# A change to a kernel

A Trainium2 kernel in raw Bass. Each change is traced through the code before it is run; then its result is given, and at the end why.

## The reference

~~~python
import jax, jax.numpy as jnp
from jax import lax
import numpy as np
D_MODEL = 1024
BATCH = 1
SEQ = 1024
DEPTH = 2
N_MIXERS = 2
N_CONV_LAYERS = (DEPTH + 1) // 2
N_GLA_LAYERS = DEPTH // 2
PLE_DIM = 256
CONV_WIDTH = 31
GLA_HEADS = 4
GLA_QK = D_MODEL // 2
GLA_V = D_MODEL
GLA_DK = GLA_QK // GLA_HEADS
GLA_DV = GLA_V // GLA_HEADS
GLA_GATE_RANK = 16
GLA_GATE_TAU = 16.0
GLA_CHUNK = 64
GLA_IN = 2 * GLA_QK + 2 * GLA_V + GLA_GATE_RANK
FFN_HIDDEN = 2816
FFN_CONV_WIDTH = 3
EPS_RMS = 1e-6
EPS_LN = 1e-5
kernel_name = 'hybrid_conformer_gla_convffn'
def rms_norm(x, g):
    xf = x.astype(jnp.float32)
    y = xf * lax.rsqrt(jnp.mean(xf * xf, axis=-1, keepdims=True) + EPS_RMS)
    return (y * g.astype(jnp.float32)).astype(x.dtype)
def layer_norm(x, g, b):
    xf = x.astype(jnp.float32)
    mu = jnp.mean(xf, axis=-1, keepdims=True)
    xc = xf - mu
    y = xc * lax.rsqrt(jnp.mean(xc * xc, axis=-1, keepdims=True) + EPS_LN)
    return (y * g.astype(jnp.float32) + b.astype(jnp.float32)).astype(x.dtype)
def causal_dwconv(x, w, b):
    k_w, c = w.shape
    y = lax.conv_general_dilated(
        x, w[:, None, :].astype(x.dtype), window_strides=(1,), padding=[(k_w - 1, 0)],
        dimension_numbers=('NWC', 'WIO', 'NWC'), feature_group_count=c)
    return y + b.astype(x.dtype)
def conformer_conv(h, w_pw1, b_pw1, w_dw, b_dw, ln_g, ln_b, w_pw2, b_pw2):
    u = h @ w_pw1 + b_pw1
    a, gt = jnp.split(u, 2, axis=-1)
    u = a * jax.nn.sigmoid(gt)
    u = causal_dwconv(u, w_dw, b_dw)
    u = jax.nn.silu(layer_norm(u, ln_g, ln_b))
    return u @ w_pw2 + b_pw2
def gla(h, w_in, w_gate_up, b_gate, g_norm, w_out):
    bsz, seq, _ = h.shape
    n_chunks = seq // GLA_CHUNK
    proj = h @ w_in
    q, k, v, r, z_lr = jnp.split(
        proj, [GLA_QK, 2 * GLA_QK, 2 * GLA_QK + GLA_V, 2 * GLA_QK + 2 * GLA_V], axis=-1)
    logit = (z_lr @ w_gate_up + b_gate).astype(jnp.float32)
    log_a = jax.nn.log_sigmoid(logit) / GLA_GATE_TAU
    def to_chunks(t, d):
        t = t.astype(jnp.float32).reshape(bsz, n_chunks, GLA_CHUNK, GLA_HEADS, d)
        return t.transpose(0, 3, 1, 2, 4)
    qc = to_chunks(q, GLA_DK) * (GLA_DK ** -0.5)
    kc = to_chunks(k, GLA_DK)
    vc = to_chunks(v, GLA_DV)
    bcum = jnp.cumsum(to_chunks(log_a, GLA_DK), axis=3)
    b_last = bcum[..., -1:, :]
    q_e = qc * jnp.exp(bcum)
    k_i = kc * jnp.exp(-bcum)
    k_d = kc * jnp.exp(b_last - bcum)
    scores = jnp.einsum('bhncd,bhnsd->bhncs', q_e, k_i)
    causal = jnp.tril(jnp.ones((GLA_CHUNK, GLA_CHUNK), dtype=bool))
    scores = jnp.where(causal, scores, 0.0)
    o_intra = jnp.einsum('bhncs,bhnsv->bhncv', scores, vc)
    decay = jnp.exp(b_last[..., 0, :])
    xs = (jnp.moveaxis(q_e, 2, 0), jnp.moveaxis(k_d, 2, 0), jnp.moveaxis(vc, 2, 0), jnp.moveaxis(decay, 2, 0))
    def step(state, inp):
        qe_c, kd_c, v_c, dec_c = inp
        o_c = jnp.einsum('bhcd,bhdv->bhcv', qe_c, state)
        state = state * dec_c[..., None] + jnp.einsum('bhcd,bhcv->bhdv', kd_c, v_c)
        return state, o_c
    s0 = jnp.zeros((bsz, GLA_HEADS, GLA_DK, GLA_DV), jnp.float32)
    _, o_inter = lax.scan(step, s0, xs)
    o = o_intra + jnp.moveaxis(o_inter, 0, 2)
    o = o.transpose(0, 2, 3, 1, 4).reshape(bsz, seq, GLA_HEADS, GLA_DV)
    o = o * lax.rsqrt(jnp.mean(o * o, axis=-1, keepdims=True) + EPS_RMS)
    o = o * g_norm.astype(jnp.float32).reshape(GLA_HEADS, GLA_DV)
    o = o.reshape(bsz, seq, GLA_V).astype(h.dtype) * jax.nn.silu(r)
    return o @ w_out
def conv_ffn(h, w_up, w_dw, b_dw, w_down):
    u = h @ w_up
    u = causal_dwconv(u, w_dw, b_dw)
    a, b = jnp.split(u, 2, axis=-1)
    return (jax.nn.silu(a) * b) @ w_down
def setup_inputs(seed: int = 0) -> dict:
    key = jax.random.key(seed)
    ks = iter(jax.random.split(key, 32))
    f32 = jnp.float32
    def nrm(shape, scale):
        return jax.random.normal(next(ks), shape, f32) * scale
    def gain(shape):
        return 1.0 + nrm(shape, 0.01)
    out_scale = (2.0 * DEPTH) ** -0.5
    return {
        'x': jax.random.normal(next(ks), (BATCH, SEQ, D_MODEL), f32),
        'p': jax.random.normal(next(ks), (DEPTH, BATCH, SEQ, PLE_DIM), f32),
        'norm_mix': gain((DEPTH, D_MODEL)),
        'norm_ffn': gain((DEPTH, D_MODEL)),
        'ple_norm': gain((DEPTH, D_MODEL)),
        'ple_proj': nrm((DEPTH, PLE_DIM, D_MODEL), PLE_DIM ** -0.5 * out_scale),
        'ple_gate': nrm((DEPTH, D_MODEL, D_MODEL), D_MODEL ** -0.5),
        'ffn_up': nrm((DEPTH, D_MODEL, 2 * FFN_HIDDEN), D_MODEL ** -0.5),
        'ffn_dw': nrm((DEPTH, FFN_CONV_WIDTH, 2 * FFN_HIDDEN), FFN_CONV_WIDTH ** -0.5),
        'ffn_dw_b': nrm((DEPTH, 2 * FFN_HIDDEN), 0.01),
        'ffn_down': nrm((DEPTH, FFN_HIDDEN, D_MODEL), FFN_HIDDEN ** -0.5 * out_scale),
        'cv_pw1': nrm((N_CONV_LAYERS, D_MODEL, 2 * D_MODEL), D_MODEL ** -0.5),
        'cv_pw1_b': nrm((N_CONV_LAYERS, 2 * D_MODEL), 0.01),
        'cv_dw': nrm((N_CONV_LAYERS, CONV_WIDTH, D_MODEL), CONV_WIDTH ** -0.5),
        'cv_dw_b': nrm((N_CONV_LAYERS, D_MODEL), 0.01),
        'cv_ln_g': gain((N_CONV_LAYERS, D_MODEL)),
        'cv_ln_b': nrm((N_CONV_LAYERS, D_MODEL), 0.01),
        'cv_pw2': nrm((N_CONV_LAYERS, D_MODEL, D_MODEL), D_MODEL ** -0.5 * out_scale),
        'cv_pw2_b': nrm((N_CONV_LAYERS, D_MODEL), 0.01),
        'gla_in': nrm((N_GLA_LAYERS, D_MODEL, GLA_IN), D_MODEL ** -0.5),
        'gla_gate_up': nrm((N_GLA_LAYERS, GLA_GATE_RANK, GLA_QK), GLA_GATE_RANK ** -0.5),
        'gla_gate_b': nrm((N_GLA_LAYERS, GLA_QK), 0.1),
        'gla_norm': gain((N_GLA_LAYERS, GLA_V)),
        'gla_out': nrm((N_GLA_LAYERS, GLA_V, D_MODEL), GLA_V ** -0.5 * out_scale),
        'final_norm': gain((D_MODEL,)),
    }
def reference(x, p, norm_mix, norm_ffn, ple_norm, ple_proj, ple_gate, ffn_up, ffn_dw, ffn_dw_b,
              ffn_down, cv_pw1, cv_pw1_b, cv_dw, cv_dw_b, cv_ln_g, cv_ln_b, cv_pw2, cv_pw2_b,
              gla_in, gla_gate_up, gla_gate_b, gla_norm, gla_out, final_norm):
    h = x
    for i in range(DEPTH):
        j = i // N_MIXERS
        hn = rms_norm(h, norm_mix[i])
        if i % N_MIXERS == 0:
            mix = conformer_conv(hn, cv_pw1[j], cv_pw1_b[j], cv_dw[j], cv_dw_b[j],
                                 cv_ln_g[j], cv_ln_b[j], cv_pw2[j], cv_pw2_b[j])
        else:
            mix = gla(hn, gla_in[j], gla_gate_up[j], gla_gate_b[j], gla_norm[j], gla_out[j])
        h = h + mix
        h = h + conv_ffn(rms_norm(h, norm_ffn[i]), ffn_up[i], ffn_dw[i], ffn_dw_b[i], ffn_down[i])
        e = p[i] @ ple_proj[i]
        gate = jax.nn.sigmoid(rms_norm(h, ple_norm[i]) @ ple_gate[i])
        h = h + gate * e
    return rms_norm(h, final_norm)
_drawn_inputs = setup_inputs
def setup_inputs(seed=0):
    import zlib
    import numpy as np
    out = dict(_drawn_inputs(seed))
    spreads = {}
    factors = {'norm_mix': 8.0,
     'norm_ffn': 8.0,
     'ple_norm': 64.0,
     'ffn_dw_b': 8.0,
     'cv_pw1_b': 8.0,
     'cv_dw_b': 8.0,
     'cv_ln_g': 8.0,
     'cv_ln_b': 8.0,
     'cv_pw2_b': 5.223,
     'gla_gate_b': 5.007,
     'gla_norm': 56.626,
     'final_norm': 32.498,
     'ple_gate': 2.878}
    for name, (base, spread) in spreads.items():
        noise = np.random.default_rng([zlib.crc32(name.encode()), seed]).standard_normal(out[name].shape)
        drawn = base * np.exp(spread * noise) if base else spread * noise
        out[name] = __import__('jax').numpy.asarray(drawn.astype(out[name].dtype))
    for name, factor in factors.items():
        out[name] = (out[name] * factor).astype(out[name].dtype)
    return out
~~~

## The kernel

This version passes the check below. Parts that the changes do not touch are left out, as marked.

~~~python
from contextlib import ExitStack
import concourse.bass as bass
from concourse import mybir
F32 = mybir.dt.float32
F32R = mybir.dt.float32r
U32 = mybir.dt.uint32
ALU = mybir.AluOpType
ACT = mybir.ActivationFunctionType
ds = bass.ds
D, S, HID = 1024, 1024, 2816
P = 128
HALF = 512
CT = D // P
FT = HID // P
TAPS = 31
N_PE, N_POOL = 5, 10
HEADS, CHUNK = 4, 64
NCH = S // CHUNK
RANK = 16
TAU = 16.0
EPS_RMS, EPS_LN = 1e-6, 1e-5
GROUP = 6
FFN_GROUPS = [GROUP, GROUP, GROUP, FT - 3 * GROUP]
def param_columns():
    at, cols = {}, 0
# ... lines 26 to 29 left out
        at[name] = cols
# ... lines 31 to 34 left out
    def add(name, blocks, kt, evacuated=True):
# ... lines 36 to 54 left out
def trunk(nc, xT, pT, w_pw1, w_pw2, w_up, w_down, w_emb, w_gate, w_in, w_z, w_gate_up, w_out, params, ident_in,
# ... lines 56 to 59 left out
    def first_block(name):
        return PLAN[name][0]
    def pairs_of(name):
        return PLAN[name][1] // 2
    def kt_of(name):
        return PLAN[name][2]
    def first_evac(name):
        return PLAN[name][3]
    def kt_after(name):
        i = names.index(name) + 1
        return kt_of(names[i]) if i < len(names) else 0
    FILL = {n: i for i, n in enumerate(["mix0", "conv", "ffn0", "ple0", "mix1", "gla", "ffn1", "ple1"])}
# ... lines 72 to 75 left out
    h_spill = nc.dram_tensor("h_spill", (P, CT, S), F32).ap()
    r_spill = nc.dram_tensor("r_spill", (CT, P, S), F32).ap()
    KB = 1024
    base = (nc.sbuf_base + 63) // 64 * 64
    cursor = [base]
    def place(name, shape, dt, offset=None):
        size = 4
        for n in shape[1:]:
            size *= n
        if offset is None:
            offset = cursor[0]
            cursor[0] = offset + (size + 31) // 32 * 32
        return nc.alloc_sbuf_tensor_at(name, list(shape), dt, offset=offset), offset
    h, h_at = place("h", [P, CT, S], F32)
    act_hi, ah_at = place("act_hi", [P, CT, S], F32R)
    act_lo, al_at = place("act_lo", [P, CT, S], F32R)
    gat, g_at = place("gat", [P, GROUP, 2, S], F32R)
    TW = S + 32
    tmp, t_at = place("tmp", [P, 6, TW], F32)
    rs, _ = place("rs", [P, S], F32)
    raw = [place(f"raw{j}", [P, CT * P], F32)[0] for j in range(2)]
    whi = [place(f"whi{j}", [P, CT * P], F32R)[0] for j in range(2)]
    wlo = [place(f"wlo{j}", [P, CT * P], F32R)[0] for j in range(2)]
# ... lines 99 to 105 stand in the diff
    y = place("conv_y", [P, CT, S], F32, g_at)[0]
    gate_up = place("gate_up", [RANK, HEADS * P], F32, diag_at)[0]
    z_raw = place("z_raw", [P, CT * RANK], F32, diag_at + 2 * KB)[0]
    dec = place("dec", [P, HEADS, NCH], F32, diag_at + 3 * KB)[0]
    prod = place("prod", [P, 3, S], F32, g_at + 32 * KB)[0]
    pool_acc = place("pool_acc", [P, S], F32, g_at + 44 * KB)[0]
    u_hi = place("u_hi", [P, TW], F32R, t_at + TW * 4)[0]
    u_lo = place("u_lo", [P, TW], F32R, t_at + 4 * TW * 4)[0]
    emb = place("emb", [P, CT, S], F32, g_at)[0]
    ple = place("ple", [P, 2, 2 * S], F32R, g_at + 32 * KB)[0]
    ple_raw = place("ple_raw", [P, 2 * S], F32, t_at + 2 * TW * 4)[0]
    z_hi = place("z_hi", [P, CT, P], F32R, t_at + 2 * TW * 4)[0]
    z_lo = place("z_lo", [P, CT, P], F32R, t_at + 3 * TW * 4)[0]
    qe = place("qe", [P, HEADS, S], F32, g_at)[0]
    ki = place("ki", [P, HEADS, S], F32, g_at + 16 * KB)[0]
# ... lines 121 to 132 stand in the diff
    def T(i, lo=0, hi=S):
        return tmp[:, i, lo:hi]
    def row(x, m, lo=0, hi=S):
        return x[:, ds(m, 1), lo:hi].rearrange("p a b -> p (a b)")
    def col(name, m):
        return prm[:, ds(COL[name] + m, 1)]
    with ExitStack() as ctx:
        def sem(name):
            return ctx.enter_context(nc.semaphore(name))
        consts_in = sem("consts_in")
        x_in = [sem(f"x_in{c}") for c in range(CT)]
        raw_in = [sem("raw_in0"), sem("raw_in1")]
        w_hi, w_lo = sem("w_hi"), sem("w_lo")
        mm_done = sem("mm_done")
        evac_done = sem("evac_done")
        act_hi_ready, act_ready = sem("act_hi_ready"), sem("act_ready")
        acc_done, sq_done = sem("acc_done"), sem("sq_done")
        stat_mm, var_done, std_done, rs_ready = sem("stat_mm"), sem("var_done"), sem("std_done"), sem("rs_ready")
        tap0_a, tap0_b, taps, silu_a = sem("tap0_a"), sem("tap0_b"), sem("taps"), sem("silu_a")
        gat_hi_ready, gat_ready = sem("gat_hi_ready"), sem("gat_ready")
        glu_gate, glu, conv_tap0, conv_tap = sem("glu_gate"), sem("glu"), sem("conv_tap0"), sem("conv_tap")
        centred, scaled, conv_silu, pads = sem("centred"), sem("scaled"), sem("conv_silu"), sem("pads")
        product, pool_tap, u_hi_ready, u_ready, diag_ready, conv_mm, conv_sum = (sem(n) for n in (
            "product", "pool_tap", "u_hi_ready", "u_ready", "diag_ready", "conv_mm", "conv_sum"))
        dw_ready, mean_ready, csq_done, var_mm = sem("dw_ready"), sem("mean_ready"), sem("csq_done"), sem("var_mm")
        ple_in, ple_hi, ple_lo = sem("ple_in"), sem("ple_hi"), sem("ple_lo")
        emb_mm, emb_done = sem("emb_mm"), sem("emb_done")
        gate_sig, gate_mul, h_gated = sem("gate_sig"), sem("gate_mul"), sem("h_gated")
        scan_in, z_zero, z_hi_ready, z_ready, z_mm, z_done = (sem(n) for n in (
            "scan_in", "z_zero", "z_hi_ready", "z_ready", "z_mm", "z_done"))
# ... lines 163 to 173 stand in the diff
        def _(sp):
            def load(t, j, src):
                if not isinstance(t, int) or t >= 2:
                    sp.wait_ge(w_lo, t - 1)
                n = src.shape[-1]
                sp.dma_start(raw[j][:, 0:n], src).then_inc(raw_in[j], 16)
            def phase(name, even, odd, between=None):
                t0 = first_block(name)
                if between:
                    load(t0, 0, even(0))
                    load(t0 + 1, 1, odd(0))
                    between()
                with sp.Fori(1 if between else 0, pairs_of(name)) as i:
                    load(t0 + 2 * i, 0, even(i))
                    load(t0 + 2 * i + 1, 1, odd(i))
            def at(w, m, lo=0, hi=None):
                return w[ds(m, 1), :, lo:hi if hi is not None else w.shape[2]].rearrange("a p n -> p (a n)")
            def channel_mixer(layer):
                first = 0
                for b, pairs in enumerate(FFN_GROUPS):
                    phase(f"up{layer}{b}", lambda i, f=first: at(w_up[layer], f + i),
                          lambda i, f=first: at(w_up[layer], FT + f + i))
                    lo, hi = first * P, (first + pairs) * P
# ... lines 197 to 282 left out
        def _(pe):
            def products(out, kt, w, x, before_k=None):
                last = None
                for k in range(kt):
                    if before_k is not None:
                        before_k(k)
                    (wh, wl), (xh, xl) = w(k), x(k)
                    steps = [(wh, xh, 0), (wh, xh, 1), (wh, xl, 0), (wh, xl, 1), (wl, xh, 0), (wl, xh, 1)]
                    for n, (a, b, half) in enumerate(steps):
                        cols = slice(half * HALF, (half + 1) * HALF)
                        last = nc.tensor.matmul(out[:, cols], a, b[:, cols], start=(k == 0 and n < 2),
                                                stop=(k == kt - 1 and n >= 4))
                return last
            def slot(j):
# ... lines 297 to 307 stand in the diff
                        wh, wl = slot(j)(k)
                        steps = [(wh, xh, 0), (wh, xh, 1), (wh, xl, 0), (wh, xl, 1), (wl, xh, 0), (wl, xh, 1)]
                        for n, (a, b, half) in enumerate(steps):
                            cols = slice(half * HALF, (half + 1) * HALF)
                            last = nc.tensor.matmul(psum[j][:, cols], a, b[:, cols], start=(k == 0 and n < 2),
                                                    stop=(k == CT - 1 and n >= 4))
                        if k == CT - 1:
                            last.then_inc(mm_done, 1)
            def stream_block(name, i, j, x, before_k=None):
                t = first_block(name) + 2 * i + j
                v = first_evac(name) + 2 * i + j
                pe.wait_ge(w_lo, t + 1)
                if not isinstance(v, int) or v >= 2:
                    pe.wait_ge(evac_done, v - 1)
# ... lines 322 to 330 stand in the diff
                with pe.Fori(1, pairs_of(name)) as i:
                    for j in range(2):
                        stream_block(name, i, j, act)
            def column_sums(name):
                pe.wait_ge(acc_done, (CT + 1) * (STAT[name] + 1))
                for half in range(2):
                    cols = slice(half * HALF, (half + 1) * HALF)
                    last = nc.tensor.matmul(PX[:, cols], ones[:, :], T(5)[:, cols], start=True, stop=True)
                last.then_inc(stat_mm, 1)
            def channel_mixer(layer):
# ... lines 341 to 350 left out
                for n in range(CT):
# ... lines 352 to 356 left out
                    last = products(psum[2 + n % 2], 2,
# ... lines 358 to 369 left out
            def conv(m):
# ... lines 371 to 374 left out
                for n, tap in enumerate(PE_TAPS):
                    steps = [(0, u_hi, 0), (0, u_hi, 1), (0, u_lo, 0), (0, u_lo, 1), (1, u_hi, 0), (1, u_hi, 1)]
                    for k, (part, u, half) in enumerate(steps):
                        last = nc.tensor.matmul(PY[:, half * HALF:(half + 1) * HALF], diag[:, n, part, :],
# ... lines 379 to 391 left out
            for m in range(CT):
                pe.wait_ge(csq_done, m + 1)
                for half in range(2):
                    cols = slice(half * HALF, (half + 1) * HALF)
                    last = nc.tensor.matmul(PY[:, cols], ones[:, :], T(3 * (m % 2))[:, cols], start=(m == 0),
# ... lines 397 to 406 left out
            for hd, out in enumerate([PX, PY, psum[0], psum[1]]):
                if hd == 2:
                    pe.wait_ge(evac_done, first_evac("kq"))
                for half in range(2):
                    cols = slice(half * HALF, (half + 1) * HALF)
                    last = nc.tensor.matmul(out[:, cols], gate_up[:, hd * P:(hd + 1) * P], tmp[0:RANK, 5, cols],
# ... lines 413 to 416 left out
            with pe.Fori(0, pairs_of("v")) as i:
                for j in range(2):
                    stream_block("v", i, j, act)
                for j in range(2):
                    pe.wait_ge(evac_done, first_evac("v") + 2 * i + j + 1)
                    pe.wait_ge(v_done, 2 * i + 1)
                    for st in range(8):
                        last = nc.tensor.transpose(psum[2 + j][:, st * P:(st + 1) * P], T(j)[:, st * P:(st + 1) * P],
                                                   ident[:, :])
                    last.then_inc(vt_mm, 1)
            pe.wait_ge(kq_done, 3 * HEADS)
            for n in range(4):
                pe.wait_ge(v_done, CT + 1) if n < 2 else pe.wait_ge(kd_done, 2 * (n - 1))
                for a in range(2):
                    for hd in range(HEADS):
                        s0 = (2 * n + a) * P
# ... lines 433 to 495 stand in the diff
        def _(act):
            def weight_high(t, j, kt):
                if kt == 0:
                    return
                if isinstance(t, int):
                    fills = t // 2 + 1
                    if t >= 2:
                        act.wait_ge(mm_done, t - 1)
                    act.wait_ge(raw_in[j], 16 * fills)
                nc.scalar.activation(whi[j][:, 0:kt * P], raw[j][:, 0:kt * P], ACT.Copy).then_inc(w_hi, 1)
            def ahead(name, i, j, kt):
                if kt == 0:
                    return
                t0 = first_block(name)
                act.wait_ge(mm_done, t0 + 2 * i + j + 1)
                act.wait_ge(raw_in[j], 16 * (t0 // 2 + i + 2))
                nc.scalar.activation(whi[j][:, 0:kt * P], raw[j][:, 0:kt * P], ACT.Copy).then_inc(w_hi, 1)
            def loop(name, body):
                n = pairs_of(name)
                with act.Fori(0, n - 1) as i:
                    body(i, kt_of(name))
                body(n - 1, kt_after(name))
# ... lines 518 to 529 left out
            def channel_mixer(layer, ready, value):
                fill_high(f"ffn{layer}", f"g_ffn{layer}", ready, value, first_block(f"up{layer}0"))
                root(f"ffn{layer}")
                q0, w, bias = layer * FT, f"ffn_dw{layer}", f"ffn_b{layer}"
# ... lines 534 to 646 left out
            def h_phase(name, stat):
                def body(i, kt):
                    for j in range(2):
                        ahead(name, i, j, kt)
                        square(stat, 2 * i + j, evac_done, first_evac(name) + 2 * i + j + 1)
                loop(name, body)
# ... lines 653 to 678 left out
            act.wait_ge(h_out, 16)
            def v(i, kt):
                ahead("v", i, 0, kt)
                ahead("v", i, 1, kt)
                for j in range(2):
                    act.wait_ge(vt_mm, 2 * i + j + 2)
                    nc.scalar.activation(v_nat[:, :, ds((2 * i + j) * P, P)],
                                         psum[2 + j][:, :].rearrange("p (a b) -> p a b", a=8), ACT.Copy).then_inc(v_done, 1)
            loop("v", v)
            for n in range(4):
                act.wait_ge(kdt_mm, n + 1)
# ... lines 690 to 723 stand in the diff
        @block.vector
        def _(dve):
            dv = nc.vector
            def zero_acc(stat):
                dv.memset(T(5), 0.0).then_inc(acc_done, 1)
            def accumulate(stat, m, n_squares):
                dve.wait_ge(sq_done, n_squares + m + 1)
                dve.wait_ge(acc_done, (CT + 1) * STAT[stat] + m + 1)
                dv.tensor_tensor(T(5), T(5), T(4), ALU.add).then_inc(acc_done, 1)
            def squares_before(stat):
# ... lines 734 to 751 left out
            def evacuate(name, i, j, out, scalar=None):
                v = first_evac(name) + 2 * i + j
                dve.wait_ge(mm_done, first_block(name) + 2 * i + j + 1)
                if scalar is None:
                    dv.tensor_tensor(out, psum[j][:, :], rs[:, :], ALU.mult).then_inc(evac_done, 1)
                else:
                    dv.scalar_tensor_tensor(out, psum[j][:, :], scalar, rs[:, :], ALU.mult, ALU.mult).then_inc(evac_done, 1)
                return v + 1
# ... lines 760 to 879 left out
            dv.tensor_scalar(T(2), PX[:, :], 1.0 / D, None, ALU.mult).then_inc(mean_ready, 1)
            dve.wait_ge(mean_ready, 1)
            with dve.Fori(0, CT) as m:
                dv.tensor_tensor(row(y, m), row(y, m), T(2), ALU.subtract).then_inc(centred, 1)
            dve.wait_ge(var_mm, CT)
            dv.tensor_scalar(rs[:, :], PY[:, :], 1.0 / D, EPS_LN, ALU.mult, ALU.add).then_inc(var_done, 1)
            inverse("var")
            dve.wait_ge(centred, CT)
# ... lines 888 to 898 stand in the diff
                                                    ALU.add).then_inc(evac_done, 1)
# ... lines 900 to 905 stand in the diff
            dve.wait_ge(z_mm, 1)
            dv.tensor_tensor(tmp[0:RANK, 5, 0:S], PX[0:RANK, :], rs[0:RANK, :], ALU.mult).then_inc(z_done, 1)
            for hd, src in enumerate([PX, PY, psum[0], psum[1]]):
                dve.wait_ge(logit_mm, hd + 1)
                dv.tensor_scalar(T(hd), src[:, :], col("gate_b", hd), None, ALU.add).then_inc(logit_done, 1)
            dve.wait_ge(logit_done, HEADS)
            dve.wait_ge(scan_in, 16)
            with dve.Fori(0, HEADS) as hd:
                a0, d0 = 6 * hd, 4 * hd + 1
                lt = tmp[:, ds(hd, 1), 0:S].rearrange("p a b -> p (a b)")
# ... lines 916 to 928 left out
                dve.wait_ge(evac_done, v)
                dv.tensor_tensor(row(ki, hd), row(ki, hd), lt, ALU.mult).then_inc(kq_done, 1)
                dv.tensor_tensor(row(kd, hd), row(kd, hd), lt, ALU.mult).then_inc(kq_done, 1)
                dve.wait_ge(kq_done, 3 * hd + 2)
                v = evacuate("kq", hd, 1, lt, float(P) ** -0.5)
                dve.wait_ge(evac_done, v)
                dve.wait_ge(gate_dve, d0 + 4)
                dv.tensor_tensor(row(qe, hd), row(qe, hd), lt, ALU.mult).then_inc(kq_done, 1)
            dve.wait_ge(kq_done, 3 * HEADS)
            with dve.Fori(0, CT // 2) as i:
# ... lines 939 to 952 stand in the diff
            dve.wait_ge(consts_in, 96)
            def mask_scores(n2):
# ... lines 955 to 974 stand in the diff
                    else:
# ... lines 976 to 1009 stand in the diff
            for m in range(2):
                dv.scalar_tensor_tensor(T(m), h[:, m, :], col("g_final", m), rs[:, :], ALU.mult, ALU.mult).then_inc(final_done, 1)
            with dve.Fori(1, CT // 2) as i:
                for j in range(2):
                    dve.wait_ge(out_done[j], 16 * i)
                    dv.scalar_tensor_tensor(T(j), row(h, 2 * i + j), col("g_final", 2 * i + j), rs[:, :], ALU.mult,
                                            ALU.mult).then_inc(final_done, 1)
def kernel(**inputs):
# ... lines 1018 to 1024 left out
    def cols(v):
# ... lines 1026 to 1035 left out
    arrays = {
# ... lines 1037 to 1040 left out
        "w_up": np.stack([blocks(w) for w in a["ffn_up"]]),
        "w_down": np.stack([blocks(w) for w in a["ffn_down"]]),
        "w_emb": np.ascontiguousarray(a["ple_proj"].reshape(2, 2, P, 2, 4 * P).transpose(0, 3, 2, 1, 4)).reshape(2, 2, P, CT * P),
        "w_gate": np.stack([blocks(w) for w in a["ple_gate"]]),
        "w_in": blocks(np.ascontiguousarray(g_in[:, :n_qkvr])),
        "w_z": np.ascontiguousarray(g_in[:, n_qkvr:].reshape(CT, P, RANK).transpose(1, 0, 2)).reshape(P, CT * RANK),
        "w_gate_up": np.ascontiguousarray(a["gla_gate_up"][0]),
        "w_out": blocks(a["gla_out"][0]),
        "params": np.ascontiguousarray(np.concatenate([cols(v) for v in parts], axis=1)),
# ... lines 1050 to 1057 stand in the diff
    out = nc.dram_tensor("outT", (CT, P, S), F32, kind="ExternalOutput").ap()
    trunk(nc, *args, out)
    r = run_bass_kernel_spmd(nc, [arrays], core_ids=[0])
    return np.ascontiguousarray(np.asarray(r.results[0]["outT"]).reshape(D, S).T).reshape(1, S, D)
~~~

## The check

Each version is built for the chip and then run in the instruction-level simulator with its race detector on. The run must end, and the outputs must be finite and agree with the reference within bounds. A version can fail by a data race, a semaphore race, a deadlock, NaN or inf, wrong values, a read of memory that it has not written, or a refusal by the build. The simulator fills memory that was never written with NaN and refuses most reads of bytes that still belong to an earlier tile.

## Change 1, to the kernel above

~~~diff
--- before.py
+++ after.py
@@ -99,7 +99,7 @@
     prm, _ = place("prm", [P, NCOL], F32)
     ident, _ = place("ident", [P, P], F32)
     ones, _ = place("ones", [P, P], F32)
-    causal, _ = place("causal", [P, HEADS * CHUNK], U32)
+    causal, _ = place("causal", [P, P], U32)
     diag, diag_at = place("diag", [P, N_PE, 2, P], F32R)
     dw_hi, _ = place("dw_hi", [P, N_PE * CT], F32R)
     dw_lo, _ = place("dw_lo", [P, N_PE * CT], F32)
@@ -121,12 +121,12 @@
     kd = place("kd", [P, HEADS, S], F32, g_at + 32 * KB)[0]
     v_nat = place("v_nat", [P, CT, D], F32, h_at)[0]
     kd_nat = [place("kd_nat0", [P, 8, 256], F32, t_at)[0], place("kd_nat1", [P, 8, 256], F32, t_at + 4 * TW * 4)[0]]
-    oT = place("oT", [P, CT, S], F32, ah_at)[0]
-    state = place("state", [P, 2, HEADS, 256], F32, al_at)[0]
-    scT = place("scT", [P, 2, HEADS * CHUNK], F32, al_at + 8 * KB)[0]
+    state = place("state", [P, 2, HEADS, 256], F32, g_at + 32 * KB)[0]
+    scT = place("scT", [P, 2, HEADS * P], F32, g_at + 40 * KB)[0]
+    o_junk = place("o_junk", [P, HEADS, 256], F32, g_at + 44 * KB)[0]
     r_in = place("r_in", [P, CT, S], F32, g_at)[0]
-    o_sq = place("o_sq", [P, 2, S], F32, g_at + 32 * KB)[0]
-    o_ss = place("o_ss", [P, S], F32, g_at + 40 * KB)[0]
+    o_ss, o_var, o_rstd = (place(n, [P, CT, HEADS], F32, diag_at + 3 * KB + 512 + 128 * i)[0]
+                           for i, n in enumerate(["o_ss", "o_var", "o_rstd"]))
     assert cursor[0] <= nc.sbuf_usable_end, (cursor[0], nc.sbuf_usable_end)
     psum = [nc.alloc_psum_tensor(f"psum{i}", [P, S], F32) for i in range(4)]
     PX, PY = psum[2], psum[3]
@@ -163,11 +163,12 @@
         logit_mm, logit_done, gate_act, gate_dve, kq_done = (sem(n) for n in (
             "logit_mm", "logit_done", "gate_act", "gate_dve", "kq_done"))
         vt_mm, v_done, kdt_mm, kd_done = sem("vt_mm"), sem("v_done"), sem("kdt_mm"), sem("kd_done")
-        r_silu, r_out, h_out, h_in, r_back = sem("r_silu"), [sem("r_out0"), sem("r_out1")], sem("h_out"), sem("h_in"), sem("r_back")
+        r_silu, r_out, h_out = sem("r_silu"), [sem("r_out0"), sem("r_out1")], sem("h_out")
+        h_in, r_back = [sem(f"h_in{n}") for n in range(3)], [sem(f"r_back{n}") for n in range(3)]
         sc_zero, sc_mm, sc_done, u_mm, state_done, o_mm, o_done = (sem(n) for n in (
             "sc_zero", "sc_mm", "sc_done", "u_mm", "state_done", "o_mm", "o_done"))
-        osq_done, oss_done, ovar_mm, ovar_done, ostd_done, ors_ready, o_scaled, o_gated = (sem(n) for n in (
-            "osq_done", "oss_done", "ovar_mm", "ovar_done", "ostd_done", "ors_ready", "o_scaled", "o_gated"))
+        oss_done, ovar_done, ostd_done, ors_ready, o_scaled, ot_mm, o_gated = (sem(n) for n in (
+            "oss_done", "ovar_done", "ostd_done", "ors_ready", "o_scaled", "ot_mm", "o_gated"))
         final_done, out_done = sem("final_done"), [sem("out_done0"), sem("out_done1")]
         block = ctx.enter_context(nc.Block())
         @block.sync
@@ -297,11 +298,13 @@
                 return lambda k: (whi[j][:, k * P:(k + 1) * P], wlo[j][:, k * P:(k + 1) * P])
             def act(k):
                 return act_hi[:, k, :], act_lo[:, k, :]
-            def first_pair(name, fill):
+            def first_pair(name, fill, before_k=None):
                 pe.wait_ge(w_lo, first_block(name) + 2)
                 if first_evac(name):
                     pe.wait_ge(evac_done, first_evac(name))
                 for k in range(CT):
+                    if before_k:
+                        before_k(k)
                     pe.wait_ge(act_ready, CT * FILL[fill] + k + 1)
                     xh, xl = act(k)
                     for j in range(2):
@@ -322,9 +325,9 @@
                 products(psum[j], kt_of(name), slot(j), x, before_k).then_inc(mm_done, 1)
             def act_filled(fill):
                 return lambda k: pe.wait_ge(act_ready, CT * FILL[fill] + k + 1)
-            def phase(name, fill):
+            def phase(name, fill, before_k=None):
                 if fill:
-                    first_pair(name, fill)
+                    first_pair(name, fill, before_k)
                 else:
                     stream_block(name, 0, 0, act)
                     stream_block(name, 0, 1, act)
@@ -433,63 +436,85 @@
                         last = nc.tensor.transpose(psum[2 + n % 2][:, (4 * a + hd) * P:(4 * a + hd + 1) * P],
                                                    kd[:, hd, s0:s0 + P], ident[:, :])
                 last.then_inc(kdt_mm, 1)
-            phase("r", None)
             def scores(n2):
-                pe.wait_ge(kd_done, 8)
                 if n2 >= 2:
                     pe.wait_ge(sc_done, n2 - 1)
-                for j in range(2):
-                    c0 = (2 * n2 + j) * CHUNK
-                    for hd in range(HEADS):
-                        o0 = (n2 % 2) * HALF + hd * CHUNK
-                        last = nc.tensor.matmul(PY[j * CHUNK:(j + 1) * CHUNK, o0:o0 + CHUNK], ki[:, hd, c0:c0 + CHUNK],
-                                                qe[:, hd, c0:c0 + CHUNK], start=True, stop=True)
+                for hd in range(HEADS):
+                    c0 = (n2 % 2) * HALF + hd * P
+                    last = nc.tensor.matmul(psum[1][:, c0:c0 + P], ki[:, hd, n2 * P:(n2 + 1) * P],
+                                            qe[:, hd, n2 * P:(n2 + 1) * P], start=True, stop=True)
                 last.then_inc(sc_mm, 1)
             def update(n):
-                if n == NCH - 1:
-                    return
-                if n < 2:
-                    pe.wait_ge(evac_done, first_evac("out"))
-                else:
-                    pe.wait_ge(state_done, n - 1)
+                if n >= 1:
+                    pe.wait_ge(state_done, n)
                 lo, hi = (n % 2) * CHUNK, (n % 2 + 1) * CHUNK
                 for hd in range(HEADS):
-                    last = nc.tensor.matmul(psum[n % 2][:, hd * 256:(hd + 1) * 256],
+                    last = nc.tensor.matmul(PY[:, hd * 256:(hd + 1) * 256],
                                             kd_nat[hd // 2][lo:hi, n // 2, (hd % 2) * P:(hd % 2 + 1) * P],
                                             v_nat[lo:hi, n // 2, hd * 256:(hd + 1) * 256], start=True, stop=True)
                 last.then_inc(u_mm, 1)
-            def outputs(n):
+            def intra(n2):
+                pe.wait_ge(sc_done, n2 + 1)
+                if n2 >= 1:
+                    pe.wait_ge(o_done, n2)
+                for hd in range(HEADS):
+                    c0 = hd * P
+                    last = nc.tensor.matmul(PX[:, hd * 256:(hd + 1) * 256], scT[:, n2 % 2, c0:c0 + P],
+                                            v_nat[:, n2, hd * 256:(hd + 1) * 256], start=(hd % 2 == 0), stop=False,
+                                            skip_group_check=True)
+                return last
+            def inter(n):
+                pe.wait_ge(state_done, n)
                 lo, hi = (n % 2) * CHUNK, (n % 2 + 1) * CHUNK
-                if n >= 1:
-                    pe.wait_ge(state_done, n)
-                if n >= 2:
-                    pe.wait_ge(o_done, n - 1)
-                pe.wait_ge(sc_done, n // 2 + 1)
-                for c in range(CT):
-                    hd = c // 2
-                    out = PX[:, (n % 2) * HALF + c * CHUNK:(n % 2) * HALF + (c + 1) * CHUNK]
-                    if n >= 1:
-                        nc.tensor.matmul(out, state[:, n % 2, hd, (c % 2) * P:(c % 2 + 1) * P],
-                                         qe[:, hd, n * CHUNK:(n + 1) * CHUNK], start=True, stop=False)
-                    last = nc.tensor.matmul(out, v_nat[lo:hi, n // 2, c * P:(c + 1) * P],
-                                            scT[lo:hi, n // 2 % 2, hd * CHUNK:(hd + 1) * CHUNK],
-                                            start=(n == 0), stop=True)
+                for hd in range(HEADS):
+                    last = nc.tensor.matmul(PX[lo:hi, hd * 256:(hd + 1) * 256], qe[:, hd, n * CHUNK:(n + 1) * CHUNK],
+                                            state[:, n % 2, hd, :], start=False, stop=(n % 2 == 1),
+                                            skip_group_check=True)
+                return last
+            def r_half(m, part):
+                if part == 0:
+                    pe.wait_ge(w_lo, first_block("r") + m + 1)
+                    pe.wait_ge(evac_done, first_evac("r") + m)
+                j = m % 2
+                for k in range(part * CT // 2, (part + 1) * CT // 2):
+                    (wh, wl), (xh, xl) = slot(j)(k), act(k)
+                    steps = [(wh, xh, 0), (wh, xh, 1), (wh, xl, 0), (wh, xl, 1), (wl, xh, 0), (wl, xh, 1)]
+                    for n, (a, b, half) in enumerate(steps):
+                        cols = slice(half * HALF, (half + 1) * HALF)
+                        last = nc.tensor.matmul(psum[0][:, cols], a, b[:, cols], start=(k == 0 and n < 2),
+                                                stop=(k == CT - 1 and n >= 4))
+                if part == 1:
+                    last.then_inc(mm_done, 1)
+            pe.wait_ge(evac_done, first_evac("r"))
+            pe.wait_ge(kd_done, 8)
+            scores(0)
+            for n2 in range(CT):
+                update(2 * n2)
+                if n2 + 1 < CT:
+                    scores(n2 + 1)
+                last = intra(n2)
+                if n2 > 0:
+                    last = inter(2 * n2)
                 last.then_inc(o_mm, 1)
-            scores(0)
-            for n2 in range(NCH // 2):
-                update(2 * n2)
-                if n2 + 1 < NCH // 2:
-                    scores(n2 + 1)
-                outputs(2 * n2)
-                update(2 * n2 + 1)
-                outputs(2 * n2 + 1)
-            for hd in range(HEADS):
-                pe.wait_ge(oss_done, hd + 1)
-                for half in range(2):
-                    cols = slice(half * HALF, (half + 1) * HALF)
-                    last = nc.tensor.matmul(PX[:, cols], ones[:, :], o_ss[:, cols], start=True, stop=True)
-                last.then_inc(ovar_mm, 1)
-            phase("out", "gla")
+                r_half(n2, 0)
+                if n2 + 1 < CT:
+                    update(2 * n2 + 1)
+                inter(2 * n2 + 1).then_inc(o_mm, 1)
+                r_half(n2, 1)
+            def transpose_outputs(c):
+                if c >= 2:
+                    pe.wait_ge(o_gated, c - 1)
+                elif c == 0:
+                    pe.wait_ge(o_done, CT)
+                for st in range(CT):
+                    if c == 0:
+                        pe.wait_ge(o_scaled, st + 1)
+                    last = nc.tensor.transpose(psum[2 + c % 2][:, st * P:(st + 1) * P], v_nat[:, st, c * P:(c + 1) * P],
+                                               ident[:, :])
+                last.then_inc(ot_mm, 1)
+            transpose_outputs(0)
+            transpose_outputs(1)
+            phase("out", "gla", lambda k: transpose_outputs(k + 1) if 1 <= k < CT - 1 else None)
             channel_mixer(1)
             column_sums("final")
         @block.scalar
@@ -690,34 +715,42 @@
                 for g in range(2):
                     src = psum[2 + n % 2][:, :].rearrange("p (a g b) -> p a g b", a=2, g=2)[:, :, g, :]
                     nc.scalar.activation(kd_nat[g][:, 2 * n:2 * n + 2, :], src, ACT.Copy).then_inc(kd_done, 1)
-            def r(i, kt):
-                for j in range(2):
-                    m = 2 * i + j
-                    ahead("r", i, j, kt)
-                    act.wait_ge(evac_done, first_evac("r") + m + 1)
-                    nc.scalar.activation(T(2 + j), T(2 + j), ACT.Silu).then_inc(r_silu, 1)
+            def squares(n2):
+                act.wait_ge(o_done, n2 + 1)
+                for hd in range(HEADS):
+                    nc.scalar.activation(o_junk[:, hd, :], v_nat[:, n2, hd * 256:(hd + 1) * 256], ACT.Square,
+                                         accum_out=o_ss[:, n2, hd:hd + 1]).then_inc(oss_done, 1)
+            def o_root(n2):
+                act.wait_ge(ovar_done, n2 + 1)
+                nc.scalar.activation(o_var[:, n2, :], o_var[:, n2, :], ACT.Sqrt).then_inc(ostd_done, 1)
+            def r(m):
+                kt = kt_of("r") if m < CT - 2 else kt_after("r")
+                ahead("r", m // 2, m % 2, kt)
+                act.wait_ge(evac_done, first_evac("r") + m + 1)
+                nc.scalar.activation(T(2 + m % 2), T(2 + m % 2), ACT.Silu).then_inc(r_silu, 1)
+                if m < CT - 2:
                     act.wait_ge(r_silu, m + 1)
-                    act.dma_start(r_spill[ds(m, 1)].rearrange("a p n -> p (a n)"), T(2 + j)).then_inc(r_out[j], 16)
-            loop("r", r)
-            for n in range(NCH):
-                act.wait_ge(o_mm, n + 1)
-                nc.scalar.activation(oT[:, :, n * CHUNK:(n + 1) * CHUNK],
-                                     PX[:, (n % 2) * HALF:(n % 2 + 1) * HALF].rearrange("p (c b) -> p c b", c=CT),
-                                     ACT.Copy).then_inc(o_done, 1)
-            for j in range(2):
-                act.wait_ge(r_out[j], 16 * CT // 2)
-            act.dma_start(r_in[:, :, :], r_spill.rearrange("c p n -> p c n")).then_inc(r_back, 16)
-            act.dma_start(h[:, :, :], h_spill).then_inc(h_in, 16)
-            act.wait_ge(o_done, NCH)
-            for hd in range(HEADS):
-                if hd >= 1:
-                    act.wait_ge(oss_done, hd)
-                nc.scalar.activation(o_sq[:, :, :], oT[:, 2 * hd:2 * hd + 2, :], ACT.Square).then_inc(osq_done, 1)
-                act.wait_ge(ovar_done, hd + 1)
-                nc.scalar.activation(T(hd), T(hd), ACT.Sqrt).then_inc(ostd_done, 1)
-            with act.Fori(0, CT) as m:
+                    act.dma_start(r_spill[m], T(2 + m % 2)).then_inc(r_out[m % 2], 16)
+            for m in range(CT - 1):
+                squares(m)
+                r(m)
+                o_root(m)
+            squares(CT - 1)
+            o_root(CT - 1)
+            r_parts = [(0, 1), (1, 2), (2, CT - 2)]
+            for n, (lo, hi) in enumerate(r_parts):
+                act.wait_ge(r_out[n % 2], 16 if n < 2 else 16 * (CT // 2 - 1))
+                if n == 2:
+                    act.wait_ge(r_out[1], 16 * (CT // 2 - 1))
+                act.dma_start(r_in[:, lo:hi, :], r_spill[lo:hi].rearrange("c p n -> p c n")).then_inc(r_back[n], 16)
+            r(CT - 1)
+            for m in range(CT):
                 act.wait_ge(o_gated, m + 1)
-                nc.scalar.activation(row(act_hi, m), row(r_in, m), ACT.Copy).then_inc(act_hi_ready, 1)
+                nc.scalar.activation(act_hi[:, m, :], r_in[:, m, :], ACT.Copy).then_inc(act_hi_ready, 1)
+                if m == CT - 2:
+                    act.wait_ge(ot_mm, CT)
+                    for n, (lo, hi) in enumerate([(0, 1), (1, 2), (2, CT)]):
+                        act.dma_start(h[:, lo:hi, :], h_spill[:, lo:hi, :]).then_inc(h_in[n], 16)
             h_phase("out", "ffn1")
             channel_mixer(1, evac_done, first_evac("out"))
             root("final")
@@ -888,11 +921,13 @@
             with dve.Fori(0, CT) as m:
                 dv.scalar_tensor_tensor(row(y, m), row(y, m), col("ln_g", m), rs[:, :], ALU.mult,
                                         ALU.mult).then_inc(scaled, 1)
-            def h_phase(name, stat, bias=None):
+            def h_phase(name, stat, bias=None, reloaded=None):
                 zero_acc(stat)
-                with dve.Fori(0, CT // 2) as i:
+                def pair(i):
                     for j in range(2):
                         m = 2 * i + j
+                        if reloaded and isinstance(i, int):
+                            dve.wait_ge(reloaded[j], 16)
                         dve.wait_ge(mm_done, first_block(name) + m + 1)
                         if bias:
                             dv.scalar_tensor_tensor(row(h, m), psum[j][:, :], col(bias, m), row(h, m), ALU.add,
@@ -900,6 +935,11 @@
                         else:
                             dv.tensor_tensor(row(h, m), psum[j][:, :], row(h, m), ALU.add).then_inc(evac_done, 1)
                         accumulate(stat, m, squares_before(stat))
+                pair(0)
+                if reloaded:
+                    dve.wait_ge(reloaded[2], 16)
+                with dve.Fori(1, CT // 2) as i:
+                    pair(i)
             h_phase("pw2", "ffn0", "pw2_b")
             channel_mixer(0)
             norm_fill("mix1", "g_mix1")
@@ -939,14 +979,7 @@
                 for j in range(2):
                     dve.wait_ge(vt_mm, 2 * i + 1)
                     evacuate("v", i, j, T(j))
-            for j in range(2):
-                dve.wait_ge(mm_done, first_block("r") + j + 1)
-                dv.tensor_tensor(T(2 + j), psum[j][:, :], rs[:, :], ALU.mult).then_inc(evac_done, 1)
-            with dve.Fori(1, CT // 2) as i:
-                for j in range(2):
-                    dve.wait_ge(r_out[j], 16 * i)
-                    evacuate("r", i, j, T(2 + j))
-            dve.wait_ge(mm_done, first_block("out"))
+            dve.wait_ge(kdt_mm, 4)
             for j in range(2):
                 dv.memset(scT[:, j, :], 0.0).then_inc(sc_zero, 1)
             dve.wait_ge(sc_zero, 2)
@@ -955,20 +988,17 @@
                 dve.wait_ge(sc_mm, n2 + 1)
                 if n2 >= 2:
                     dve.wait_ge(o_mm, 2 * (n2 - 1))
-                dv.copy_predicated(scT[:, n2 % 2, :], causal[:, :],
-                                   PY[:, (n2 % 2) * HALF:(n2 % 2) * HALF + HEADS * CHUNK]).then_inc(sc_done, 1)
-            mask_scores(0)
-            for n in range(NCH):
-                if n % 2 == 0 and n // 2 + 1 < NCH // 2:
-                    mask_scores(n // 2 + 1)
-                if n == NCH - 1:
-                    break
+                mask = causal[:, :].rearrange("p (a c) -> p a c", a=1).to_broadcast([P, HEADS, P])
+                dv.copy_predicated(scT[:, n2 % 2, :].rearrange("p (h c) -> p h c", h=HEADS), mask,
+                                   psum[1][:, (n2 % 2) * HALF:(n2 % 2 + 1) * HALF].rearrange(
+                                       "p (h c) -> p h c", h=HEADS)).then_inc(sc_done, 1)
+            def next_state(n):
                 dve.wait_ge(u_mm, n + 1)
                 if n >= 1:
                     dve.wait_ge(state_done, n)
                     dve.wait_ge(o_mm, n)
                 for hd in range(HEADS):
-                    u = psum[n % 2][:, hd * 256:(hd + 1) * 256]
+                    u = PY[:, hd * 256:(hd + 1) * 256]
                     out = state[:, (n + 1) % 2, hd, :]
                     if n == 0:
                         last = dv.tensor_copy(out, u)
@@ -976,34 +1006,56 @@
                         last = dv.scalar_tensor_tensor(out, state[:, n % 2, hd, :], dec[:, hd, n:n + 1], u, ALU.mult,
                                                        ALU.add)
                 last.then_inc(state_done, 1)
-            for hd in range(HEADS):
-                dve.wait_ge(osq_done, hd + 1)
-                if hd >= 1:
-                    dve.wait_ge(ovar_mm, hd)
-                dv.tensor_tensor(o_ss[:, :], o_sq[:, 0, :], o_sq[:, 1, :], ALU.add).then_inc(oss_done, 1)
-                dve.wait_ge(ovar_mm, hd + 1)
-                dv.tensor_scalar(T(hd), PX[:, :], 1.0 / 256, EPS_RMS, ALU.mult, ALU.add).then_inc(ovar_done, 1)
-                dve.wait_ge(ostd_done, hd + 1)
-                dv.reciprocal(T(hd), T(hd)).then_inc(ors_ready, 1)
-            dve.wait_ge(r_back, 16)
-            dve.wait_ge(ors_ready, HEADS)
-            with dve.Fori(0, HEADS) as hd:
-                for j in range(2):
-                    c = 2 * hd + j
-                    dv.scalar_tensor_tensor(row(oT, c), row(oT, c), col("gla_norm", c),
-                                            tmp[:, ds(hd, 1), 0:S].rearrange("p a b -> p (a b)"), ALU.mult,
-                                            ALU.mult).then_inc(o_scaled, 1)
-                for j in range(2):
-                    c = 2 * hd + j
-                    dve.wait_ge(o_scaled, c + 1)
-                    dv.tensor_tensor(row(r_in, c), row(r_in, c), row(oT, c), ALU.mult).then_inc(o_gated, 1)
-                for j in range(2):
-                    c = 2 * hd + j
-                    dve.wait_ge(act_hi_ready, CT * FILL["gla"] + c + 1)
-                    dv.tensor_tensor(row(act_lo, c), row(r_in, c), row(act_hi, c).bitcast(F32),
-                                     ALU.subtract).then_inc(act_ready, 1)
-            dve.wait_ge(h_in, 16)
-            h_phase("out", "ffn1")
+            def o_variance(n2):
+                dve.wait_ge(oss_done, HEADS * (n2 + 1))
+                dv.tensor_scalar(o_var[:, n2, :], o_ss[:, n2, :], 1.0 / 256, EPS_RMS, ALU.mult, ALU.add).then_inc(ovar_done, 1)
+            def o_norm(n2):
+                dve.wait_ge(ostd_done, n2 + 1)
+                dv.reciprocal(o_rstd[:, n2, :], o_var[:, n2, :]).then_inc(ors_ready, 1)
+                dve.wait_ge(ors_ready, n2 + 1)
+                for hd in range(HEADS):
+                    part = v_nat[:, n2, hd * 256:(hd + 1) * 256]
+                    last = dv.tensor_scalar(part, part, o_rstd[:, n2, hd:hd + 1], None, ALU.mult)
+                last.then_inc(o_scaled, 1)
+            def evacuate_r(m):
+                if m >= 2:
+                    dve.wait_ge(r_out[m % 2], 16 * (m // 2))
+                dve.wait_ge(mm_done, first_block("r") + m + 1)
+                dv.tensor_tensor(T(2 + m % 2), psum[0][:, :], rs[:, :], ALU.mult).then_inc(evac_done, 1)
+            mask_scores(0)
+            for n2 in range(CT):
+                if n2 + 1 < CT:
+                    mask_scores(n2 + 1)
+                if n2 >= 1:
+                    o_variance(n2 - 1)
+                next_state(2 * n2)
+                if n2 >= 1:
+                    o_norm(n2 - 1)
+                if n2 + 1 < CT:
+                    next_state(2 * n2 + 1)
+                dve.wait_ge(o_mm, 2 * n2 + 2)
+                dv.tensor_copy(v_nat[:, n2, :], PX[:, :]).then_inc(o_done, 1)
+                if n2 == CT - 1:
+                    o_variance(n2)
+                    o_norm(n2)
+                evacuate_r(n2)
+            def gated_output(c):
+                dve.wait_ge(ot_mm, c + 1)
+                if c < CT - 2:
+                    dve.wait_ge(r_back[min(c, 2)], 16)
+                else:
+                    dve.wait_ge(r_silu, c + 1)
+                r = r_in[:, c, :] if c < CT - 2 else T(2 + c % 2)
+                dv.scalar_tensor_tensor(r_in[:, c, :], psum[2 + c % 2][:, :], col("gla_norm", c), r, ALU.mult,
+                                        ALU.mult).then_inc(o_gated, 1)
+            gated_output(0)
+            for c in range(CT):
+                if c + 1 < CT:
+                    gated_output(c + 1)
+                dve.wait_ge(act_hi_ready, CT * FILL["gla"] + c + 1)
+                dv.tensor_tensor(act_lo[:, c, :], r_in[:, c, :], act_hi[:, c, :].bitcast(F32),
+                                 ALU.subtract).then_inc(act_ready, 1)
+            h_phase("out", "ffn1", reloaded=h_in)
             channel_mixer(1)
             variance("final", EPS_RMS)
             inverse("final")
@@ -1050,8 +1102,8 @@
         "ident_in": np.eye(P, dtype=np.float32),
         "ones_in": np.ones((P, P), np.float32),
         "scanmask_in": np.ascontiguousarray(np.broadcast_to((pos % CHUNK != 0).astype(np.float32), (P, S))),
-        "causal_in": np.ascontiguousarray(np.tile((np.arange(P)[:, None] % CHUNK <= np.arange(CHUNK)[None, :])
-                                                  .astype(np.uint32), (1, HEADS))),
+        "causal_in": ((np.arange(P)[:, None] <= np.arange(P)[None, :])
+                      & (np.arange(P)[:, None] // CHUNK == np.arange(P)[None, :] // CHUNK)).astype(np.uint32),
     }
     nc = bacc.Bacc("TRN2", target_bir_lowering=False, num_devices=1)
     args = [nc.dram_tensor(n, v.shape, mybir.dt.from_np(v.dtype), kind="ExternalInput").ap() for n, v in arrays.items()]
~~~

### Trace

1. The hunks in order.
   - `causal` shrinks from [P, 256] to [P, P].
   - `oT`, `o_sq` and the old `o_ss` go. `state`, `scT` and the new `o_junk` sit at `g_at` + 32, 40 and 44 KB. The small `o_ss`, `o_var`, `o_rstd` sit in the `diag` area.
   - `h_in` and `r_back` become three semaphores each; `ot_mm` is new, and `osq_done` and `ovar_mm` go.
   - PE: `first_pair` and `phase` take `before_k`. The r phase is cut into `r_half` on `psum[0]`. Scores use `psum[1]`, updates PY, outputs PX. Output transposes follow.
   - ACT: squares with `accum_out`, a small Sqrt, r per block, the reload of r in three parts, and `h` in three parts.
   - DVE: `h_phase` peels its first pair; masking, state, norm and gating are rewritten.
   - Host: `causal_in` is a block-diagonal [128, 128].

2. Overlays. `kd` covers `g_at` + 32..48 KB. `state` is 2·4·256·4 = 8 KB (32..40), `scT` 2·512·4 = 4 KB (40..44), `o_junk` 4 KB (44..48), which ends exactly at `gat`'s 48 KB. Who still reads `kd`? Only the PE transposes ending in `kdt_mm`. DVE has `dve.wait_ge(kdt_mm, 4)` before the memset, and ACT waited `kdt_mm` 4 before `o_junk`. Closed.

3. `diag_at`: `dec` occupies 3072..3328. The three statistics occupy 3584..3968, below `diag`'s 5120 and clear of `z_raw` (2048..2560). The conv that read `diag` is long over. `causal` gets smaller, so space cannot fail here.

4. Entry of the PE loop. `evac_done >= first_evac("r")` frees `psum[0]` and `psum[1]` from v. `kd_done >= 8` frees PX and PY from the kd transposes.

5. Scores and mask. Trip n2=0 writes `psum[1]` columns 0..511, n2=1 columns 512..1023, so each parity has its own bank. `scores(2)` waits `sc_done >= 1`. Mask n2=2 waits `o_mm >= 2`, while `intra(0)`, the reader of `scT` slot 0, finishes at 1. The product has s on partitions and c on columns, and the mask `s <= c` in the same chunk matches. Entries outside it keep the memset zero. The mask view is [P, 4, 128] with a zero step, and output and PSUM data have the same shape. Only the data comes from PSUM.

6. Accumulation in PX. For `start=(hd % 2 == 0)`, does head 1 add onto stale data? Head 0's start clears the whole 2 KiB bank over all four quadrants, and head 1 then finds clear bits and overwrites, which is what the Trainium skill's page on PSUM states for `first_mm`. Head 2 does the same for the second bank. `inter` writes partitions 0..63 or 64..127, whole quadrants, with `start=False` onto set bits, so it adds. Chunk 0 has no inter term, which equals a zero state. Partitions 0..63 never receive `stop=True`, but that flag has no effect on the chip and the calls carry `skip_group_check=True`.

7. State. `update(n)` rewrites PY after `state_done >= n`, when `next_state(n-1)` has read it. `next_state(n)` overwrites slot (n+1)%2, last read by `inter(n-1)`, and waits `o_mm >= n`. Increments: even chunk 2·n2 gives 2·n2+1, odd gives 2·n2+2, so `o_mm = n` is exactly chunk n-1. Its own input slot is guarded by `state_done >= n`. The last is n=14, giving 15 for `inter(15)`.

8. Overwriting `v_nat[:, n2]`. The DVE copy waits `o_mm >= 2*n2+2`. Both updates and the intra product of that tile are issued earlier on PE, and matmuls complete in order. `intra(n2)` waits `o_done >= n2` before reusing PX.

9. Is there a cycle between PE, DVE and ACT? Trip 0: update(0), scores(1), intra(0), `o_mm` 1, half of r 0, update(1) needs state 1, inter(1) gives `o_mm` 2, rest of r 0. DVE: masks 0 and 1, states 1 and 2, copy, `evacuate_r(0)`. ACT: squares(0) at `o_done` 1, then r(0) at `evac_done` +1, then `o_root(0)`, which needs `ovar_done` 1 from DVE trip 1. `o_norm(0)` waits for it before `next_state(3)`; of DVE's steps r(0) waits only for the already issued `evacuate_r(0)`. Trip 4 has the same shape. Last trip: `evacuate_r(7)` follows `o_norm(7)`, which needs squares(7) and `o_root(7)`; both stand before r(7) on ACT. No cycle.

10. r blocks. `r_half(m,0)` waits `evac_done` +m, so single-buffered `psum[0]` is free. Weights for m=2 come from `ahead` in r(0); m=6,7 fill the two first "out" blocks. `mm_done` still counts eight.

11. r spill. DMAs are m=0..5, three per semaphore. `evacuate_r(2)` waits 16, `evacuate_r(4)` 32, `evacuate_r(6)` 48. Can a later DMA meet the 16 early? DMA 2 is issued only after the evacuation that waited for DMA 0, so no two of one semaphore are in flight. Reload part 2 waits both at 48. The reload overwrites `qe` and `ki`; squares(7) waited `o_done` 8, hence `o_mm` 16, hence every PE read of them. Blocks 6 and 7 stay in T(2), T(3), read after `r_silu` 7 and 8.

12. Norm. `tensor_scalar` in place on `v_nat` follows `oss_done`, so ACT has read it. `o_rstd` is read after `ors_ready`. `o_junk` reuse is ordered since `o_root(n2-1)` waits a DVE step that waited `oss_done`.

13. Output transposes. c=0 waits `o_done` 8 for PX. c=1 has no wait for PY: its last reader is `next_state(14)`, and `inter(15)` waited `state_done` 15. c=2 waits `o_gated` 1, c=7 waits 6. In "out", k=1 issues c=2 and then waits `act_ready` 2; DVE needs `ot_mm` 3 first, already issued. k=6 issues c=7 before waiting `act_ready` 7. ACT blocks on `ot_mm` 8 only after producing `act_hi` 6. It all moves. `act_hi` is overwritten only after `o_gated`, behind `ot_mm` and thus all r matmuls.

14. `h` reload waits `ot_mm` 8, the last reads of `v_nat`. `h_phase` waits `h_in[0]`, `h_in[1]`, then `h_in[2]` before the loop from 1. T(4) and T(5) held `kd_nat1`, whose PE reads are over. `psum[1]` for "out" was last read by mask 7, which `intra(7)` waited for.

15. Weighing. No race, cycle or wrong index was found. The riskiest new access is the DVE copy into `v_nat[:, n2, :]` over live v data, closed by `dve.wait_ge(o_mm, 2 * n2 + 2)`. Residual doubt lies in builder acceptance of the broadcast mask and in the partial groups. The forecast is a pass.

Verdict before the run: it passes the check (chance of passing: 82 in 100).

### Result

The version passed the check.

## Why change 1 passed

A near version gave wrong values:

~~~text
output 0 (1, 1024, 1024): relative error 7.993e-01 (under 2e-2 is asked for); farthest at (0, 730, 612): 117.63978576660156 for -29.15099334716797
~~~

From that version to this one:

~~~diff
--- before.py
+++ after.py
@@ -461,5 +461,5 @@
                     c0 = hd * P
                     last = nc.tensor.matmul(PX[:, hd * 256:(hd + 1) * 256], scT[:, n2 % 2, c0:c0 + P],
-                                            v_nat[:, n2, hd * 256:(hd + 1) * 256], start=True, stop=False,
+                                            v_nat[:, n2, hd * 256:(hd + 1) * 256], start=(hd % 2 == 0), stop=False,
                                             skip_group_check=True)
                 return last
~~~

The easiest place to break is the accumulation in `PX`. Each head's output is 256 fp32 columns, so heads 0 and 1 fill one 2 KiB bank and heads 2 and 3 the next. The intra product opens the group, and `inter` adds to it with `start=False`.

The deciding rule is on the Trainium skill's PSUM page: a matmul that starts a group clears the written-bits of the whole bank on the quadrants it writes, and a later matmul without the flag overwrites where a bit is clear. `start=(hd % 2 == 0)` clears each bank once. Heads 1 and 3 find clear bits, overwrite and set them, so every later `inter` adds.

The near version has `start=True` for every head. Head 1's start clears head 0's bits and head 3's clears head 2's. `inter` then overwrites those two heads, and their intra term is lost in every chunk from 1 on. Chunk 0 is spared, because it has no inter product. The message shows finite values with relative error 7.993e-01. It names no head, but this flag is the only line that differs, so the tie is firm.

The partitions fit too: intra writes all 128, and each `inter` writes 64, two whole quadrants.

On a chip. No chip run of this version is shown, and a pass in the simulator leaves that open.

The trace in hindsight. The forecast was right. Step 6 decided it: it names the bank-wide clear and the overwrite of head 1, the mechanism the near version breaks. Recounts hold: `state` 8 KB, `scT` 4 KB and `o_junk` 4 KB end at 48 KB; the statistics span 3584..3968; `state_done` reaches 15, `o_mm` 16, and each `r_out` 48. Step 3 rested on left-out lines for the end of the `diag` reads, and step 10 partly for the weight loads. The result settles both doubts of step 15: the builder took the broadcast mask, and the version passed the check with the groups in which partitions 0..63 never receive `stop=True`.

To carry over. When several accumulation groups share a PSUM bank and later matmuls add to them after all have been opened, check that only the first matmul issued in that bank and quadrant starts, and that the other groups use disjoint columns.
